# A change to a kernel

A Trainium2 kernel in Tile. Each change is traced through the code before it is run; then its result is given, and at the end why.

## The inputs

From the reference program:

~~~python
D_MODEL = 1024
BATCH = 1
SEQ = 256
DEPTH = 2
HEAD_DIM = 64
N_HEADS = D_MODEL // HEAD_DIM
MIX_WIDTH = N_HEADS * HEAD_DIM
N_MIXERS = 3
Q_BLOCK = 128
ROPE_THETA = 10000.0
EPS = 1e-6
NEG_INF = -1e30
BIG = 1e30
SCALE = HEAD_DIM ** -0.5
NSA_KV_HEADS = 4
NSA_CMP_LEN = 32
NSA_CMP_STRIDE = 16
NSA_SLC_LEN = 64
NSA_TOPK = 16
NSA_WINDOW = 512
NSA_Q_BLOCK = 64
A_IN = MIX_WIDTH + 6 * NSA_KV_HEADS * HEAD_DIM + 3 * N_HEADS + MIX_WIDTH
SWA_KV_HEADS = 2
SWA_WINDOW = 128
B_IN = MIX_WIDTH + 2 * SWA_KV_HEADS * HEAD_DIM + MIX_WIDTH
C_IN = 3 * MIX_WIDTH + N_HEADS + MIX_WIDTH
DEPTH_2 = 1
CHUNK = 64
N_META = 16
QBLK = 128
SB_HEADS = 8
SB_HEAD_DIM = D_MODEL // SB_HEADS
DF_HEADS = 8
DF_HEAD_DIM = D_MODEL // (2 * DF_HEADS)
SB_W = SB_HEADS * SB_HEAD_DIM
DF_QK_W = DF_HEADS * 2 * DF_HEAD_DIM
DF_V_W = DF_HEADS * 2 * DF_HEAD_DIM
IN_W = 3 * SB_W + 2 * DF_QK_W + DF_V_W
D_FF = -(-(8 * D_MODEL) // (3 * 256)) * 256
_drawn_inputs = setup_inputs
def setup_inputs(seed=0):
    out = dict(first_inputs(seed))
    for name, value in second_inputs(seed + 1).items():
        if name != "x":
            out[name + "_2"] = value
    return out
def setup_inputs(seed=0):
    import zlib
    import numpy as np
    out = dict(_drawn_inputs(seed))
    spreads = {}
    factors = {'norm_gains': 6.056,
     'a_q_gain': 8.0,
     'a_k_gain': 8.0,
     'a_cmp_pos': 3.177,
     'b_q_gain': 8.0,
     'b_k_gain': 8.0,
     'b_sinks': 64.0,
     'b_gate_2': 22.488,
     'lam_q1_2': 24.248,
     'subln_g_2': 71.064,
     'meta_2': 8.0,
     'norm_mix_g_2': 8.0,
     'w_gate_2': 4.451,
     'lam_k1_2': 7.657,
     'lam_q2_2': 8.0,
     'lam_k2_2': 8.0,
     'w_br_sb_2': 5.866,
     'norm_ffn_g_2': 8.0,
     'w_ffn_gate_2': 3.647,
     'w_ffn_up_2': 3.422,
     'w_ffn_down_2': 3.42}
    for name, (base, spread) in spreads.items():
        noise = np.random.default_rng([zlib.crc32(name.encode()), seed]).standard_normal(out[name].shape)
        drawn = base * np.exp(spread * noise) if base else spread * noise
        out[name] = jnp.asarray(drawn.astype(out[name].dtype))
    for name, factor in factors.items():
        out[name] = (out[name] * factor).astype(out[name].dtype)
    return out
~~~

## The kernel

This version passes the check below. Parts that the changes do not touch are left out, as marked.

~~~python
import math
from contextlib import ExitStack
import ml_dtypes
import numpy as np
import concourse.bass as bass
import concourse.tile as tile
from concourse import mybir
from concourse._compat import with_exitstack
F32 = mybir.dt.float32
F32R = mybir.dt.float32r
BF = mybir.dt.bfloat16
I32 = mybir.dt.int32
AF = mybir.ActivationFunctionType
OP = mybir.AluOpType
AX = mybir.AxisListType
PSUM = bass.MemoryType.PSUM
P = 128
D = 1024
T = 256
NM = 16
L = T + NM
KT = D // P
EPS = 1e-6
NEG = -1e30
FF = 2816
NF = FF // P
CH = 1024
RSQ = float(0x5F3759DF)
GI = {"q": 0, "kc": 1, "ks": 2, "kw": 3, "bq": 4, "bk": 5}
@with_exitstack
def tile_kernel(ctx: ExitStack, tc: tile.TileContext, A, out, stop=None):
    nc = tc.nc
    V, S, G, TE = nc.vector, nc.scalar, nc.gpsimd, nc.tensor
    cst = ctx.enter_context(tc.tile_pool(name="cst", bufs=1))
    wp = ctx.enter_context(tc.tile_pool(name="wp", bufs=4))
    ap_ = ctx.enter_context(tc.tile_pool(name="act", bufs=3))
    sm = ctx.enter_context(tc.tile_pool(name="small", bufs=2))
    pp = ctx.enter_context(tc.tile_pool(name="pp", bufs=1, space=PSUM))
    ctx.enter_context(tc.manual_schedule())
    def bank(shape=(P, 512)):
        return pp.tile(list(shape), F32, name="a", bufs=7)
    wst = A["wst"]
    NCHUNK = wst.shape[0]
    RAW, AHEAD = 4, 2
    raws, parts_ = [], []
    def load_w():
        i = len(raws)
        if i < NCHUNK:
            raws.append(wp.tile([P, CH], F32, name="wraw", bufs=RAW))
            nc.sync.dma_start(raws[i], wst[i])
    def split_w():
        i = len(parts_)
        if i < NCHUNK:
            hi = wp.tile([P, CH], F32R, name="whi", bufs=3)
            S.activation(hi, raws[i], AF.Copy)
            lo = wp.tile([P, CH], F32R, name="wlo", bufs=3)
            V.tensor_sub(lo, raws[i], hi.bitcast(F32))
            parts_.append((hi, lo))
            raws[i] = None
            load_w()
    wpos = [0]
    def next_w():
        i = wpos[0]
        wpos[0] += 1
        r = parts_[i]
        parts_[i] = None
        return r
    flight = []
    flags = set()
    def spawn(g, prio=5):
        flight.append([prio, g, 9])
    def sweep(lo, hi):
        for it in sorted([f for f in flight if lo <= f[2] < hi], key=lambda f: f[2]):
            try:
                p = next(it[1])
                it[0] = 5 if p is None else p
            except StopIteration:
                flight.remove(it)
    def step(mm=None, *then, split=True):
        for g in then:
            g()
        if mm is not None:
            mm()
        for f in flight:
            f[2] = f[0]
        sweep(0, 1)
        if mm is not None and split:
            split_w()
        sweep(1, 9)
    def drain(n=64):
        while flight and n:
            step()
            n -= 1
    def of(set_):
        return lambda kt: (set_[0][:, kt, :], set_[1][:, kt, :])
    def new_act(n=T):
        return (ap_.tile([P, KT, n], F32R, name="ah"), ap_.tile([P, KT, n], F32R, name="al"))
    def b_chunk(act, ps, k, nk, ncols=512, c0=0):
        def run():
            kts = CH // ncols
            hi, lo = next_w()
            for j in range(kts):
                kt = k * kts + j
                aH, aL = act(kt)
                wh = hi[:, j * ncols:(j + 1) * ncols]
                wl = lo[:, j * ncols:(j + 1) * ncols]
                for t in range(2):
                    o = ps[t][:, :ncols]
                    sl = slice(c0 + t * P, c0 + t * P + P)
                    TE.matmul(o, aH[:, sl], wh, start=kt == 0, stop=False)
                    TE.matmul(o, aH[:, sl], wl, start=False, stop=False)
                    TE.matmul(o, aL[:, sl], wh, start=False, stop=kt == nk - 1)
        return run
    def g_banks():
        return [bank() for _ in range(2)]
    def group_b(act, then=None, nk=KT, ncols=512, c0=0):
        ps = g_banks()
        n = nk // (CH // ncols)
        for k in range(n):
            if k == n - 1 and then is not None:
                step(b_chunk(act, ps, k, nk, ncols, c0))
                then(ps)
            else:
                step(b_chunk(act, ps, k, nk, ncols, c0))
    def a_half(act, o, cols, w, half):
        hi, lo = w
        for kt in range(4 * half, 4 * half + 4):
            aH, aL = act(kt)
            wh = hi[:, kt * P:(kt + 1) * P]
            wl = lo[:, kt * P:(kt + 1) * P]
            TE.matmul(o, wh, aH[:, cols], start=kt == 0, stop=False)
            TE.matmul(o, wh, aL[:, cols], start=False, stop=False)
            TE.matmul(o, wl, aH[:, cols], start=False, stop=kt == KT - 1)
    def a_chunk(act, o, cols):
        def run():
            w = next_w()
            a_half(act, o, cols, w, 0)
            a_half(act, o, cols, w, 1)
        return run
    gT = cst.tile([P, 4, KT], F32, name="gT")
    nc.scalar.dma_start(gT, A["gT"])
    xT = ap_.tile([P, KT, T], F32, name="ah")
# ... lines 143 to 149 left out
    x = cst.tile([P, 2, D], F32, name="x")
# ... lines 151 to 153 left out
    wk_cm = tc.tile_pool(name="wk1", bufs=2)
    wk = wk_cm.__enter__()
    ident = cst.tile([P, P], F32, name="ident")
    nc.gpsimd.dma_start(ident, A["ident"])
    pos_i = cst.tile([P, 2], I32, name="pos_i")
    nc.gpsimd.dma_start(pos_i, A["pos"])
    invf = cst.tile([P, 32], F32, name="invf")
    nc.gpsimd.dma_start(invf, A["invf"].to_broadcast([P, 32]))
    qkg = cst.tile([P, 6, 64], F32, name="qkg")
    nc.gpsimd.dma_start(qkg, A["qkg"][None, :, :].to_broadcast([P, 6, 64]))
    mask = wk.tile([P, 256], F32, name="mask", bufs=1)
    nc.gpsimd.dma_start(mask, A["mask"])
    cpos = cst.tile([P, 2, 16], F32, name="cpos")
    nc.gpsimd.dma_start(cpos, A["cpos"])
    cw1 = ap_.tile([P, 2, 16, 64], F32, name="al")
    cw2 = cst.tile([P, P], F32, name="cw2")
# ... lines 170 to 172 left out
    perm = cst.tile([P, P], F32, name="perm")
    nc.gpsimd.dma_start(perm, A["perm"])
    cm = cst.tile([P, 2, 2, 16], F32, name="cm")
    nc.gpsimd.dma_start(cm, A["cm"])
    gmask = cst.tile([64, 4], F32, name="gmask")
    nc.gpsimd.dma_start(gmask, A["gmask"])
    nc.gpsimd.dma_start(cw1, A["cw1"])
    def rsqrt_into(y, v, t, eng=G):
        eng.tensor_scalar(y.bitcast(I32), v.bitcast(I32), -0.5, RSQ, op0=OP.mult, op1=OP.add)
        for _ in range(3):
            eng.tensor_mul(t, y, y)
            eng.tensor_mul(t, t, v)
            eng.tensor_scalar(t, t, -0.5, 1.5, op0=OP.mult, op1=OP.add)
            eng.tensor_mul(y, y, t)
    def rms(ssq, n, width, keep=None, eng=G):
        v = sm.tile([P, 32], F32, name="rms_v")[:ssq.shape[0], :n]
        t = sm.tile([P, 32], F32, name="rsq_t")[:ssq.shape[0], :n]
        y = keep if keep is not None else sm.tile([P, 32], F32, name="rsq_y")[:ssq.shape[0], :n]
        eng.tensor_scalar(v, ssq, 1.0 / width, EPS, op0=OP.mult, op1=OP.add)
        rsqrt_into(y, v, t, eng)
        return y
    def bcast_row(rstd, dst, n):
        ps = bank()
        TE.matmul(ps[:, :n], rstd.to_broadcast([n, P]), ident[:n, :n], start=True, stop=True)
        V.tensor_copy(dst, ps[:, :n])
    junk = cst.tile([P, 512], BF, name="junk")
    def row_stats(piece, acc):
        S.activation(junk[:, :piece.shape[-1]], piece, AF.Square, accum_out=acc)
# ... lines 201 to 214 left out
    def q_stack(qn, p0, d):
        ps = bank((P, 2, T))
        for j in range(2):
            for t in range(2):
                TE.transpose(ps[:, j, t * P:(t + 1) * P],
                             qn[t][:, (p0 + j) * P:(p0 + j + 1) * P], ident)
        S.activation(d[0:64, :, 0, :], ps[0:64], AF.Copy)
        S.activation(d[64:128, :, 1, :], ps[64:128], AF.Copy)
        V.tensor_sub(d[64:128, :, 0, :], ps[0:64], d[0:64, :, 0, :].bitcast(F32))
        V.tensor_sub(d[0:64, :, 1, :], ps[64:128], d[64:128, :, 1, :].bitcast(F32))
    def k_stack(kn, h, kH, kL):
        ps = bank((P, 2, T))
        for j in range(2):
            for t in range(2):
                TE.transpose(ps[:, j, t * P:(t + 1) * P], kn[t][:, h + j, :], ident)
        S.activation(kH[:, h:h + 2, :], ps, AF.Copy)
        V.tensor_sub(kL[:, h:h + 2, :], ps, kH[:, h:h + 2, :].bitcast(F32))
    def tb(tab, t, a, b):
        return (tab[0][:, t, 0:a, None, :].to_broadcast([P, a, b, 64]),
                tab[1][:, t, 0:a, None, :].to_broadcast([P, a, b, 64]))
    def rope_mul(src, a, b, tab, t, t2):
        cb, sb = tb(tab, t, a, b)
        s4, t4 = (z.rearrange("p (a b d) -> p a b d", a=a, b=b) for z in (src, t2))
        V.tensor_mul(t4[:, :, :, 0:32], s4[:, :, :, 32:64], sb[:, :, :, 0:32])
        V.tensor_mul(t4[:, :, :, 32:64], s4[:, :, :, 0:32], sb[:, :, :, 32:64])
        G.tensor_mul(s4, s4, cb)
    def norm_group(ps, nh, a, b, tab, rs_row, kdst=None, qdst=None):
        n = nh * 64
        ssq = sm.tile([P, 2, 8], F32, name="ssqh")[:, :, :nh]
        ro = []
        for t in range(2):
            ro.append(wk.tile([P, 512], F32, name="qsrc", bufs=5)[:, :n])
            S.activation(ro[t], ps[t], AF.Copy, scale=rs_row[:, t:t + 1])
            sq = wk.tile([P, 512], F32, name="tmp", bufs=2)[:, :n]
            G.tensor_mul(sq, ro[t], ro[t])
            t2 = wk.tile([P, 512], F32, name="tmp", bufs=2)[:, :n]
            rope_mul(ro[t], a, b, tab, t, t2)
            V.tensor_reduce(ssq[:, t, :], sq.rearrange("p (h d) -> p h d", d=64), axis=AX.X, op=OP.add)
            V.tensor_add(ro[t], ro[t], t2)
            yield
        v = sm.tile([P, 2, 8], F32, name="vh")[:, :, :nh]
        y = sm.tile([P, 2, 8], F32, name="yh")[:, :, :nh]
        z = sm.tile([P, 2, 8], F32, name="zh")[:, :, :nh]
        G.tensor_scalar(v, ssq, 1.0 / 64, EPS, op0=OP.mult, op1=OP.add)
        rsqrt_into(y, v, z)
        yield
        res = []
        for t in range(2):
            o3 = ro[t].rearrange("p (h d) -> p h d", d=64)
            if kdst is not None:
                r = wk.tile([P, 8, 2, 64], F32, name="t4k", bufs=2)[:, :nh]
                V.tensor_mul(r, o3[:, :, None, :].to_broadcast([P, nh, 2, 64]),
                             y[:, t, :, None, None].to_broadcast([P, nh, 2, 64]))
                res.append(r.rearrange("p h e d -> p h (e d)"))
            else:
                V.tensor_mul(o3, o3, y[:, t, :, None].to_broadcast([P, nh, 64]))
                res.append(ro[t])
        yield
        if kdst is not None:
            for h in range(0, nh, 2):
                k_stack(res, h, *kdst)
                if h % 4 == 2:
                    yield
        else:
            qst, pair0 = qdst
            for p0 in range(0, nh // 2, 2):
                d = wk.tile([P, 2, 2, T], F32R, name="qst", bufs=4)
                qst[pair0 + p0] = d[:, 0]
                qst[pair0 + p0 + 1] = d[:, 1]
                q_stack(res, p0, d)
                yield
    ssq0 = sm.tile([P, 2, 2], F32, name="ssq0", bufs=1)
    a1 = new_act()
    for kt in range(KT):
# ... lines 289 to 291 left out
        if kt in (1, 3):
            split_w()
    act1 = of(a1)
    rstd = cst.tile([P, 2], F32, name="rstd0")
    hr = cst.tile([P, 2], F32, name="hr0")
    trig = cst.tile([P, 3, 2, 32], F32, name="trig")
    def rope_table(names):
        n = len(names)
        ct = wk.tile([P, 2, n, 64], F32, name="ct%d" % n, bufs=3 - n)
        st = wk.tile([P, 2, n, 64], F32, name="st%d" % n, bufs=3 - n)
# ... lines 302 to 309 left out
        return ct, st
    tabs = {}
    lam = cst.tile([P, 1], F32, name="lam")
    lam_init = 0.8 - 0.6 * math.exp(-0.3 * 0)
    def prepare():
        posf = sm.tile([P, 2], F32, name="rssq")
        G.tensor_copy(posf, pos_i)
        ang = wk.tile([P, 512], F32, name="tmp", bufs=2)[:, 0:128].rearrange("p (a t d) -> p a t d", a=2, t=2)
        rn = wk.tile([P, 512], F32, name="tmp", bufs=2)[:, 0:64].rearrange("p (t d) -> p t d", t=2)
        a0 = ang[:, 0]
        for t in range(2):
            G.tensor_scalar(a0[:, t, :], invf, posf[:, t:t + 1], None, op0=OP.mult)
        MAGIC = 1.5 * 2 ** 23
        c1 = 6.28125
        c2 = float((np.array([2 * math.pi - c1], np.float32).view(np.uint32)
                    & np.uint32(0xFFFFF000)).view(np.float32)[0])
        c3 = float(np.float32(2 * math.pi - c1 - c2))
        G.tensor_scalar(rn, a0, 1.0 / (2 * math.pi), MAGIC, op0=OP.mult, op1=OP.add)
        G.tensor_scalar(rn, rn, -MAGIC, None, op0=OP.add)
        yield
        for c in (c1, c2, c3):
            V.scalar_tensor_tensor(a0, rn, -c, a0, op0=OP.mult, op1=OP.add)
        V.tensor_scalar(ang[:, 1], a0, math.pi / 2, None, op0=OP.add)
        V.tensor_scalar(rn, ang[:, 1], math.pi, -2 * math.pi, op0=OP.is_gt, op1=OP.mult)
        V.tensor_add(ang[:, 1], ang[:, 1], rn)
        pi_lo = float(np.nextafter(np.float32(math.pi), np.float32(0)))
        V.tensor_scalar(ang, ang, pi_lo, -pi_lo, op0=OP.min, op1=OP.max)
        S.activation(trig[:, 0:2], ang, AF.Sin)
        V.tensor_scalar(trig[:, 2], trig[:, 0], -1.0, None, op0=OP.mult)
        tabs["c"] = rope_table([None])
        for t in range(2):
            for cg in range(2):
                row_stats(x[:, t, cg * 512:(cg + 1) * 512], ssq0[:, cg, t:t + 1])
        yield
        r = sm.tile([P, 2], F32, name="rssq")
        G.tensor_add(r, ssq0[:, 0, :], ssq0[:, 1, :])
        rms(r, 2, D, keep=rstd)
        G.tensor_scalar(hr, rstd, 0.5, None, op0=OP.mult)
        yield
        tabs["k"] = rope_table(["ks", "kw"])
        tabs["q"] = rope_table(["q"])
        lamv = wk.tile([P, 4, 64], F32, name="sm_f", bufs=1)
        nc.sync.dma_start(lamv, A["lamv"][None, :, :].to_broadcast([P, 4, 64]))
        for _ in range(4):
            yield
        lv = lamv.rearrange("p (a b) d -> p a b d", b=2)
        lp = lv[:, :, 0, :]
        G.tensor_mul(lp, lp, lv[:, :, 1, :])
        ls = sm.tile([P, 2], F32, name="rssq")
        V.tensor_reduce(ls, lp, axis=AX.X, op=OP.add)
        S.activation(ls, ls, AF.Exp)
        G.tensor_sub(lam, ls[:, 0:1], ls[:, 1:2])
        G.tensor_scalar(lam, lam, lam_init, None, op0=OP.add)
    kH = wk.tile([P, 8, T], F32R, name="kH", bufs=1)
    kL = wk.tile([P, 8, T], F32R, name="kL", bufs=1)
    VS = wk.tile([P, 2, 512], F32, name="VS", bufs=1)
    kcH = wk.tile([P, 64], F32R, name="kcH", bufs=1)
    kcL = wk.tile([P, 64], F32R, name="kcL", bufs=1)
    vbd = wk.tile([64, 4, 64], F32, name="vbd", bufs=1)
    gate = cst.tile([P, 2, 3, 16], F32, name="gate")
    def compress(ps):
        kv = []
        for t in range(2):
            o = wk.tile([P, 512], F32, name="qsrc", bufs=5)
            S.activation(o, ps[t], AF.Copy, scale=rstd[:, t:t + 1])
            t2 = wk.tile([P, 512], F32, name="tmp", bufs=2)[:, :256]
            rope_mul(o[:, :256], 1, 4, tabs["c"], t, t2)
            V.tensor_add(o[:, :256], o[:, :256], t2)
            kv.append(o)
        yield
        blks = []
        for kind in range(2):
# ... lines 382 to 386 left out
            kt2 = wk.tile([P, 4, P], F32, name="tmp", bufs=2)
# ... lines 388 to 396 left out
            blk = wk.tile([P, 16, 64], F32, name="t4k", bufs=2)
            G.memset(blk, 0.0)
            b4 = blk.rearrange("p j (g c) -> p g c j", g=4)
            for g in range(4):
                for h in range(2):
                    src = kt2[:, g, 8 * h:8 * h + 120].rearrange("p (c j) -> p c j", j=8)
                    G.tensor_add(b4[:, g, 0:15, 8 * h:8 * h + 8], src,
                                 cpos[:, kind, None, 8 * h:8 * h + 8].to_broadcast([P, 15, 8]))
            blks.append(blk)
            yield
        yield
        hid = bank()
        for kind in range(2):
            for j in range(16):
                TE.matmul(hid[0:64, kind * 64:kind * 64 + 64], blks[kind][:, j, :], cw1[:, kind, j, :],
                          start=j == 0, stop=j == 15)
        h0 = wk.tile([64, P], F32, name="h0", bufs=1)
        h1 = wk.tile([64, P], F32, name="h1", bufs=1)
        V.tensor_copy(h0, hid[0:64, 0:P])
        V.tensor_mul(h1, h0, h0)
        V.tensor_scalar(h1, h1, 0.044715, 1.0, op0=OP.mult, op1=OP.add)
        V.tensor_mul(h1, h1, h0)
        yield
        S.activation(h1, h1, AF.Tanh, scale=math.sqrt(2.0 / math.pi))
        V.tensor_scalar(h1, h1, 0.5, 0.5, op0=OP.mult, op1=OP.add)
        V.tensor_mul(h1, h1, h0)
        yield
        pt = bank()
        TE.transpose(pt[:, 0:64], h1, ident[0:64, 0:64])
        hT = wk.tile([P, 64], F32, name="sm_f", bufs=1)
        V.tensor_copy(hT, pt[:, 0:64])
        yield
        pt = bank()
        TE.matmul(pt[0:64, 0:P], hT, cw2, start=True, stop=True)
        V.tensor_copy(h1, pt[0:64, 0:P])
        cssq = sm.tile([64, 2], F32, name="oss")[:, 0:1]
        S.activation(h0[:, 0:64], h1[:, 0:64], AF.Square, accum_out=cssq)
        crs = rms(cssq, 1, 64)
        for g in range(4):
            V.tensor_scalar(vbd[:, g, :], h1[:, 64:128], gmask[:, g:g + 1], None, op0=OP.mult)
        yield
        yield
        kcd = wk.tile([64, 2, 64], F32, name="sm_f", bufs=1)
        for e in range(2):
            V.scalar_tensor_tensor(kcd[:, e, :], h1[:, 0:64], crs, qkg[0:64, GI["kc"], :],
                                   op0=OP.mult, op1=OP.mult)
        yield
        pt = bank()
        TE.transpose(pt[:, 0:64], kcd.rearrange("p e d -> p (e d)"), ident[0:64, 0:64])
        V.tensor_copy(kcH, pt[:, 0:64])
        V.tensor_sub(kcL, pt[:, 0:64], kcH.bitcast(F32))
        flags.add("compress")
    def values(ps):
        for t in range(2):
            S.activation(VS[:, t, :], ps[t], AF.Copy, scale=rstd[:, t:t + 1])
        flags.add("values")
        yield
    def branch_gates(pz):
        gl = wk.tile([48, T], F32, name="sm_f", bufs=1)
        S.activation(gl, pz[0:48, 0:T], AF.Copy)
        yield
        pt = bank()
        for t in range(2):
            TE.transpose(pt[:, 48 * t:48 * t + 48], gl[:, t * P:(t + 1) * P], ident[0:48, 0:48])
            S.activation(gate[:, t].rearrange("p b h -> p (b h)"), pt[:, 48 * t:48 * t + 48], AF.Tanh,
                         scale=hr[:, t:t + 1])
        G.tensor_scalar(gate, gate, 0.5, 0.5, op0=OP.mult, op1=OP.add)
        flags.add("gates")
        yield
    PcT = {}
    def cmp_attend(half):
        while not {"compress", "gates"} <= flags or not all(4 * half + j in qst for j in range(4)):
            yield
        pc = bank((P, 2, 4, 2, 16))
        for h in range(8 * half, 8 * half + 8):
            g, r = divmod(h, 4)
            q = qst[h // 2][:, h % 2, :]
            for t in range(2):
                o = pc[:, t, r, g - 2 * half, :]
                TE.matmul(o, q[:, t * P:(t + 1) * P], kcH[:, g * 16:g * 16 + 16],
                          start=h == 8 * half and t == 0, stop=False, skip_group_check=True)
                TE.matmul(o, q[:, t * P:(t + 1) * P], kcL[:, g * 16:g * 16 + 16], start=False,
                          stop=h == 8 * half + 7 and t == 1, skip_group_check=True)
        s = wk.tile([P, 2, 8, 16], F32, name="cs", bufs=1)
        pc4 = pc.rearrange("p t r g c -> p t (r g) c")
        cmb = [cm[:, i, :, None, :].to_broadcast([P, 2, 8, 16]) for i in range(2)]
        V.tensor_add(s, pc4, cmb[0])
        mx = sm.tile([P, 2, 8], F32, name="cmx", bufs=1)
        V.tensor_reduce(mx, s, axis=AX.X, op=OP.max)
        G.tensor_sub(s, s, mx[:, :, :, None].to_broadcast([P, 2, 8, 16]))
        yield
        S.activation(s, s, AF.Exp, scale=0.125)
        ss = sm.tile([P, 2, 8], F32, name="css", bufs=1)
        V.tensor_reduce(ss, s, axis=AX.X, op=OP.add)
        V.reciprocal(ss, ss)
        gv = gate[:, :, 0, 8 * half:8 * half + 8].rearrange("p t (g r) -> p t r g", g=2)
        ssv = ss.rearrange("p t (r g) -> p t r g", g=2)
        V.tensor_mul(ssv, ssv, gv)
        G.tensor_mul(s, s, cmb[1])
        pz_ = wk.tile([P, 2, 4, 64], F32, name="pcz", bufs=1)
        G.memset(pz_, 0.0)
        for t in range(2):
            G.tensor_mul(pz_[:, t, :, 32 * half:32 * half + 32].rearrange("p r (g c) -> p r g c", g=2),
                         s[:, t].rearrange("p (r g) c -> p r g c", g=2),
                         ssv[:, t, :, :, None].to_broadcast([P, 4, 2, 16]))
        yield
        while half and unit["pv"] < 8:
            yield
        d = wk.tile([64, 4, T], F32, name="pcT", bufs=1)
        for r0 in range(0, 4, 2):
            pt = bank((P, 2, T))
            for j in range(2):
                for t in range(2):
                    TE.transpose(pt[0:64, j, t * P:(t + 1) * P], pz_[:, t, r0 + j, :], ident)
            S.activation(d[:, r0:r0 + 2, :], pt[0:64], AF.Copy)
        PcT[half] = d
        yield
    pos, unit = {}, {"sc": 0, "tr": 0, "pv": 0, "n": 0}
    def attend(u, lanes, score, m2, dst, cmp_h=None, sink=None):
        mx = sm.tile([P, 2, 2], F32, name="mx", bufs=3)
        nm = sm.tile([P, 2, 2], F32, name="nm", bufs=3)
        su = sm.tile([P, 2, 2], F32, name="su", bufs=3)
        pr = {}
        for t in range(2):
# ... lines 521 to 523 left out
            pr[t] = wk.tile([P, 2, nk], F32, name="pr_%d" % t, bufs=3)
# ... lines 525 to 528 left out
        if sink is not None:
            sk = sm.tile([P, 2, 2], F32, name="sk", bufs=3)
# ... lines 531 to 557 left out
        for b in range(2):
# ... lines 559 to 562 left out
            pT.append(wk.tile([P, 384], F32, name="pT", bufs=3))
            S.activation(pT[b], tp[:, 0:384], AF.Copy)
        yield 2
        while unit["pv"] != u or (cmp_h is not None and ("values" not in flags or cmp_h // 8 not in PcT)):
            yield 2
        unit["pv"] += 1
        for b, (vals, half, pair, first, last) in enumerate(lanes):
            if pair not in pos:
                pos[pair] = pp.tile([P, T], F32, name="pv", bufs=1)
# ... lines 572 to 577 left out
        if half == 1:
            ob = wk.tile([P, T], F32, name="ob", bufs=3)
# ... lines 580 to 583 left out
            f = wk.tile([P, T], F32, name="sm_f", bufs=1)
# ... lines 585 to 589 left out
    def starter(make, ready, total):
        def go():
            u = unit["n"]
            if u < total and ready(u) and unit["tr"] >= u - 2:
                spawn(make(u), 4)
                unit["n"] += 1
        return go
    def z_row(rstd):
        row = wk.tile([P, T], F32, name="rowb", bufs=1)
        for t in range(2):
            bcast_row(rstd[:, t:t + 1], row[:, t * P:(t + 1) * P], P)
        return row
    def silu_z(pz, row, f):
        zt = wk.tile([P, 2, T], F32, name="qsrc", bufs=5)
        V.tensor_mul(zt, pz, row[:, None, :].to_broadcast([P, 2, T]))
        sz = wk.tile([P, 2, T], F32, name="sz", bufs=3)
        S.activation(sz, zt, AF.Tanh, scale=0.5)
        G.tensor_scalar(zt, zt, 0.5, None, op0=OP.mult)
        V.scalar_tensor_tensor(sz, sz, 1.0, zt, op0=OP.add, op1=OP.mult)
        yield
        szs[f] = sz[:, 0, :]
        szs[f + 1] = sz[:, 1, :]
    def z_pair(act, row, f):
        pz = bank((P, 2, T))
        for j in range(2):
            step(a_chunk(act, pz[:, j, :], slice(0, T)))
        spawn(silu_z(pz, row, f))
    def residual(ps, cg, ssq):
        for t in range(2):
            xs = x[:, t, cg * 512:(cg + 1) * 512]
            V.tensor_add(xs, ps[t], xs)
            row_stats(xs, ssq[:, cg, t:t + 1])
    def finish_rows(ssq, keep, tiles=(0, 1)):
        v = sm.tile([P, 2], F32, name="fr_v")
        w = sm.tile([P, 2], F32, name="fr_w")
        c = slice(tiles[0], tiles[-1] + 1)
        V.tensor_add(v[:, c], ssq[:, 0, c], ssq[:, 1, c])
        V.tensor_scalar(v[:, c], v[:, c], 1.0 / D, EPS, op0=OP.mult, op1=OP.add)
        V.tensor_scalar(keep[:, c].bitcast(I32), v[:, c].bitcast(I32), -0.5, RSQ, op0=OP.mult, op1=OP.add)
        V.tensor_scalar(v[:, c], v[:, c], -0.5, None, op0=OP.mult)
        for _ in range(3):
            for t in tiles:
                k = keep[:, t:t + 1]
                V.scalar_tensor_tensor(w[:, t:t + 1], k, k, v[:, t:t + 1], op0=OP.mult, op1=OP.mult)
            for t in tiles:
                k = keep[:, t:t + 1]
                V.scalar_tensor_tensor(k, w[:, t:t + 1], 1.5, k, op0=OP.add, op1=OP.mult)
    def after_proj(ps, cg, ssq, nxt, gidx, c0, keep):
        residual(ps, cg, ssq)
        if cg == 1:
            finish_rows(ssq, keep)
        yield
        to_feat(x, cg, nxt, lambda kt: gT[:, gidx, kt:kt + 1], c0)
        yield
    OUT_ORDER = ((0, 0), (0, 1), (1, 0), (1, 1), (0, 2), (1, 2), (0, 3), (1, 3))
    def out_proj(act, nxt, gidx, c0=0, before=None):
        ssq = sm.tile([P, 2, 2], F32, name="ssq")
        keep = sm.tile([P, 2], F32, name="rstd", bufs=3)
        ps = [g_banks(), g_banks()]
        for cg, k in OUT_ORDER:
            if before is not None:
                before(cg, k)
            if k == 3:
                step(b_chunk(act, ps[cg], k, KT),
                     lambda: spawn(after_proj(ps[cg], cg, ssq, nxt, gidx, c0, keep)))
            else:
                step(b_chunk(act, ps[cg], k, KT))
        return keep
    qst, szs, pairs_done = {}, {}, set()
    spawn(prepare())
    group_b(act1, lambda ps: spawn(compress(ps)))
    group_b(act1, lambda ps: spawn(norm_group(ps, 8, 2, 4, tabs["k"], rstd, kdst=(kH, kL))))
    group_b(act1, lambda ps: spawn(norm_group(ps, 8, 1, 8, tabs["q"], rstd, qdst=(qst, 0))))
    group_b(act1, lambda ps: spawn(norm_group(ps, 8, 1, 8, tabs["q"], rstd, qdst=(qst, 4))))
    pz = bank()
    step(a_chunk(act1, pz[:, 0:T], slice(0, T)))
    spawn(branch_gates(pz))
    og = new_act()
    kHv = kH.rearrange("p (b g) t -> p b g t", b=2)
    kLv = kL.rearrange("p (b g) t -> p b g t", b=2)
    def head1(h):
        g, q = h // 4, qst[h // 2][:, h % 2, :]
        def score(t, nk, pv):
            TE.matmul(pv, q[:, t * P:(t + 1) * P], kHv[:, :, g, 0:nk], start=True, stop=False)
            TE.matmul(pv, q[:, t * P:(t + 1) * P], kLv[:, :, g, 0:nk], start=False, stop=True)
        lanes = [(lambda t, b=b: VS[:, t, b * 256 + g * 64:b * 256 + g * 64 + 64], h % 2, h // 2, b == 0, False)
                 for b in range(2)]
        return attend(h, lanes, score, mask, og, cmp_h=h)
    start1 = starter(head1, lambda u: u // 2 in qst, 16)
    rowb = z_row(rstd)
    spawn(cmp_attend(0))
    ps = g_banks()
    for k in range(4):
        step(b_chunk(act1, ps, k, KT), start1)
    spawn(values(ps))
    def z1(f):
        pz = bank((P, 2, T))
        for j in range(2):
            step(a_chunk(act1, pz[:, j, :], slice(0, T)), start1)
        spawn(silu_z(pz, rowb, f))
    z1(0)
    z1(2)
    spawn(cmp_attend(1))
    z1(4)
    z1(6)
    a2 = new_act()
    def before(start):
        def go(cg, k):
            start()
            while not {2 * k, 2 * k + 1} <= pairs_done:
                step(None, start)
        return go
    rstd1 = out_proj(of(og), a2, 1, before=before(start1))
    if stop == "nsa":
        drain()
        nc.sync.dma_start(out.rearrange("o (t p) d -> p (o t) d", p=P), x)
        wk_cm.__exit__(None, None, None)
        return
    tabs["bk"] = rope_table(["bk"])
    tabs["bq"] = rope_table(["bq"])
    sinkb = cst.tile([P, 16], F32, name="sinkb")
    nc.gpsimd.dma_start(sinkb, A["sinks"].to_broadcast([P, 16]))
    maskw = wk.tile([P, 256], F32, name="mask", bufs=1)
    nc.gpsimd.dma_start(maskw, A["maskw"])
    mT = wk.tile([P, KT, NM], F32, name="mT", bufs=1)
    nc.gpsimd.dma_start(mT, A["metaT"])
    bH = wk.tile([P, 2, T], F32R, name="kH", bufs=1)
    bL = wk.tile([P, 2, T], F32R, name="kL", bufs=1)
    VB = wk.tile([P, 2, P], F32, name="VS", bufs=1)
    act2 = of(a2)
    qst.clear()
    szs.clear()
    pairs_done.clear()
    unit.update(sc=0, tr=0, pv=0, n=0)
    row = cst.tile([P, L], F32, name="row")
    xn = new_act(L)
    def first2(ps):
        spawn(norm_group([p[:, 0:P] for p in ps], 2, 1, 2, tabs["bk"], rstd1, kdst=(bH, bL)))
        for t in range(2):
            S.activation(VB[:, t, :], ps[t][:, P:2 * P], AF.Copy, scale=rstd1[:, t:t + 1])
        spawn(norm_group([p[:, 2 * P:4 * P] for p in ps], 4, 1, 4, tabs["bq"], rstd1, qdst=(qst, 0)))
    def meta_part():
        mf = wk.tile([P, KT, NM], F32, name="mf", bufs=1)
        G.tensor_mul(mf, mT, gT[:, 2, :, None].to_broadcast([P, KT, NM]))
        G.tensor_copy(xn[0][:, :, 0:NM], mf)
        G.tensor_sub(xn[1][:, :, 0:NM], mf, xn[0][:, :, 0:NM].bitcast(F32))
        sq = wk.tile([P, KT, NM], F32, name="mf", bufs=1)
        G.tensor_mul(sq, mT, mT)
        one = wk.tile([P, P], F32, name="sm_f", bufs=1)
        G.memset(one, 1.0)
        yield
        yield
# ... lines 742 to 744 left out
        mssq = sm.tile([P, NM], F32, name="mssq", bufs=1)
        V.tensor_copy(mssq, pt[:, 0:NM])
        rms(mssq, NM, D, keep=row[:, 0:NM])
        yield
    og2 = new_act()
    def pair2(i):
        g = i // 4
        def score(t, nk, pv):
            for e in range(2):
                q = qst[i][:, e, t * P:(t + 1) * P]
                TE.matmul(pv[:, e, :], q, bH[:, g, 0:nk], start=e == 0, stop=False, skip_group_check=True)
                TE.matmul(pv[:, e, :], q, bL[:, g, 0:nk], start=False, stop=e == 1, skip_group_check=True)
        lanes = [(lambda t: VB[:, t, g * 64:g * 64 + 64], e, i, True, True) for e in range(2)]
        return attend(i, lanes, score, maskw, og2, sink=sinkb[:, 2 * i:2 * i + 2])
    start2 = starter(pair2, lambda u: u in qst, 8)
    group_b(act2, first2)
    rowb = z_row(rstd1)
    spawn(meta_part())
    group_b(act2, lambda ps: spawn(norm_group(ps, 8, 1, 8, tabs["bq"], rstd1, qdst=(qst, 2))))
    ps = g_banks()
    for k in range(2):
        step(b_chunk(act2, ps, k, KT, 256), start2)
    spawn(norm_group([p[:, 0:256] for p in ps], 4, 1, 4, tabs["bq"], rstd1, qdst=(qst, 6)))
    def z2(f):
        pz = bank((P, 2, T))
        for j in range(2):
            step(a_chunk(act2, pz[:, j, :], slice(0, T)), start2)
        spawn(silu_z(pz, rowb, f))
    for f in range(0, 8, 2):
# ... lines 774 to 781 left out
    wk_cm = tc.tile_pool(name="wk2", bufs=2, reuse_waits="tile")
    wk = wk_cm.__enter__()
    ntri = wk.tile([P, P], F32, name="ntri", bufs=1)
    nc.sync.dma_start(ntri, A["ntri"])
    none_ = wk.tile([P, P], F32, name="none", bufs=1)
    G.memset(none_, -1.0)
    cb = wk.tile([P, 368], BF, name="cb", bufs=1)
    nc.sync.dma_start(cb, A["cb"])
    sbmb, identb = cb[:, 0:240], cb[:, 240:368]
    distm = wk.tile([P, 416], F32, name="distm", bufs=1)
    nc.sync.dma_start(distm, A["distm"])
    subg = wk.tile([P, 1], F32, name="subg", bufs=1)
    nc.sync.dma_start(subg, A["subg"])
    rowq = wk.tile([P, T], F32, name="rowq", bufs=1)
    def rows_part():
        for t in range(2):
            bcast_row(rstd2[:, t:t + 1], row[:, NM + t * P:NM + (t + 1) * P], P)
        G.tensor_scalar(rowq, row[:, NM:L], P ** -0.5, None, op0=OP.mult)
        yield
    feats, tails = {}, {}
    def scaled(pz, rowb, n):
        f = wk.tile([P, L], F32, name="feat", bufs=3)[:, :n]
        V.tensor_mul(f, pz[:, :n], rowb)
        return f
    def key_part(key, pz, rowb, n, tag, ends):
        f = scaled(pz, rowb, n)
        if ends:
            e = wk.tile([P, NM], F32, name=tag + "e", bufs=4)
            G.tensor_copy(e, f[:, n - NM:n])
            tails[key] = e
        h = wk.tile([P, L], F32R, name=tag + "h", bufs=4)[:, :n]
        l = wk.tile([P, L], F32R, name=tag + "l", bufs=4)[:, :n]
        S.activation(h, f, AF.Copy)
        G.tensor_sub(l, f, h.bitcast(F32))
        feats[key] = (h, l)
        yield
    def value_part(key, pz):
# ... lines 819 to 824 left out
        v = wk.tile([P, 2, P], F32, name="fv", bufs=4)
        v2 = wk.tile([NM, P], F32, name="fv2", bufs=4)
# ... lines 827 to 833 left out
    def sb_ends(p):
        keys = [(n, 2 * p + j) for j in range(2) for n in ("sk", "sq")]
        while not all(k in tails for k in keys):
# ... lines 837 to 844 left out
        t2 = wk.tile([NM, 2, NM], F32, name="t2", bufs=2)
# ... lines 846 to 849 left out
        sp2 = wk.tile([NM, 2, NM], F32, name="sp2", bufs=2)
        V.scalar_tensor_tensor(sp2, z2, 0.0, t2, op0=OP.max, op1=OP.add)
        TE.matmul(z2, ntri[0:NM, 0:NM], sp2, start=False, stop=True, skip_group_check=True)
        ae = wk.tile([NM, 2, NM], F32, name="ae", bufs=2)
# ... lines 854 to 857 left out
    def sb_head(h):
        kh, kl = feats.pop(("sk", h))
        qh, ql = feats.pop(("sq", h))
        z = bank()[:, 0:400]
        for i, (o, kc, qc) in enumerate(((z[:, 0:T], slice(0, P), slice(0, T)),
                                         (z[:, T:400], slice(P, 2 * P), slice(112, T)))):
            TE.matmul(o, kh[:, kc], qh[:, qc], start=i == 0, stop=False, skip_group_check=True)
            TE.matmul(o, kh[:, kc], ql[:, qc], start=False, stop=False, skip_group_check=True)
# ... lines 866 to 868 left out
        a = wk.tile([P, 416], F32, name="a416", bufs=4)[:, :400]
# ... lines 870 to 873 left out
        sp = wk.tile([P, 416], F32, name="a416", bufs=4)[:, :400]
# ... lines 875 to 889 left out
        po = pp.tile([P, T], F32, name="pv", bufs=1)
# ... lines 891 to 897 left out
    def zero_part():
        for i in range(2):
            hz = wk.tile([P, 2, T], F32R, name="qzh%d" % i, bufs=1)
            lz = wk.tile([P, 2, T], F32R, name="qzl%d" % i, bufs=1)
            if i == 0:
                zero = wk.tile([P, T], F32, name="zero", bufs=1)
# ... lines 904 to 910 left out
    def df_query(h, pz):
        f = scaled(pz, row[:, NM:L], T)
        hz, lz = qz[h % 2]
        for e in range(2):
            sl = slice(64 * e, 64 * e + 64)
            S.activation(hz[sl, e, :], f[sl], AF.Copy)
            G.tensor_sub(lz[sl, e, :], f[sl], hz[sl, e, :].bitcast(F32))
        feats["dq", h] = (hz, lz)
        yield
    def df_head(h):
        kh, kl = feats.pop(("dk", h))
        hz, lz = feats.pop(("dq", h))
        bias = wk.tile([P, 416], F32, name="a416", bufs=4)
        G.tensor_scalar(bias, distm, 8.0 * 2.0 ** -(h + 1), None, op0=OP.mult)
        yield 4
        mx = sm.tile([P, 2, 2], F32, name="mx", bufs=3)
        nm = sm.tile([P, 2, 2], F32, name="nm", bufs=3)
        su = sm.tile([P, 2, 2], F32, name="su", bufs=3)
        ex = {}
        for t in range(2):
            nk, b0 = (144, 0) if t == 0 else (L, 144)
            for e in range(2):
                o = bank()[:, :nk]
                c = slice(t * P, (t + 1) * P)
                TE.matmul(o, hz[:, e, c], kh[:, :nk], start=True, stop=False)
                TE.matmul(o, hz[:, e, c], kl[:, :nk], start=False, stop=False)
                TE.matmul(o, lz[:, e, c], kh[:, :nk], start=False, stop=True)
                ex[t, e] = wk.tile([P, nk], F32, name="ex%d%d" % (t, e), bufs=2)
# ... lines 939 to 959 left out
        wT = wk.tile([P, 384], F32, name="wT", bufs=2)
# ... lines 961 to 964 left out
        wT2 = wk.tile([NM, 2 * P], F32, name="wT2", bufs=2)
# ... lines 966 to 970 left out
        od = pp.tile([P, 2, P], F32, name="pv", bufs=1)
# ... lines 972 to 976 left out
        on = wk.tile([P, 2, P], F32, name="on", bufs=2)
        S.activation(on, od, AF.Copy)
        yield
        oss = sm.tile([P, 2], F32, name="oss")
# ... lines 981 to 999 left out
    def pump():
        wait_[0] -= 1
        if jobs and wait_[0] <= 0 and jobs[0][0] in feats and jobs[0][1] in feats:
            a_, b_, f, h = jobs.pop(0)
            if f is sb_head and h % 2 == 0:
                spawn(sb_ends(h // 2), 4)
            spawn(f(h), 4)
            wait_[0] = 3
    held = []
    def a_block(cols, n, part, lead=None):
        if lead is None:
            pz = bank()
            step(a_chunk(actn, pz[:, :n], cols), pump)
        else:
            pz, w, hold = lead
            step(lambda: a_half(actn, pz[:, :n], cols, w, 1), pump)
            if hold:
                held.append(part(pz))
# ... lines 1018 to 1022 left out
    actn = of(xn)
    full, own = slice(0, L), slice(NM, L)
    lead = [(bank(), next_w()) for _ in range(2)]
    for pz, w in lead:
        def mm(pz=pz, w=w):
            a_half(actn, pz[:, :L], full, w, 0)
        step(mm, split=False)
    G.tensor_scalar(subg, subg, 1.0 - lam_init, None, op0=OP.mult)
    lead = [(pz, w, i == 0) for i, (pz, w) in enumerate(lead)]
    nc.scalar.preload_act_table_set("natural_log_exp_and_others")
    for p in range(4):
        for h in (2 * p, 2 * p + 1):
            a_block(full, L, lambda pz: key_part(("sk", h), pz, row, L, "k", True), lead.pop(0) if lead else None)
        for h in (2 * p, 2 * p + 1):
            a_block(own, T, lambda pz: key_part(("sq", h), pz, rowq, T, "q", True))
        for h in (2 * p, 2 * p + 1):
            a_block(full, L, lambda pz: value_part(("sv", h), pz))
        if p == 0:
            spawn(zero_part())
    for h in range(8):
        a_block(full, L, lambda pz: key_part(("dk", h), pz, row, L, "k", False))
        a_block(own, T, lambda pz: df_query(h, pz))
        a_block(full, L, lambda pz: value_part(("dv", h), pz))
    gt = wk.tile([P, 2, 2 * D], F32, name="gt", bufs=1)
    def gate_part(ps, cg, bg):
        for t in range(2):
            V.scalar_tensor_tensor(gt[:, t, cg * 512:(cg + 1) * 512], ps[t], rstd2[:, t:t + 1], bg,
                                   op0=OP.mult, op1=OP.add)
        yield
    for cg in range(4):
        bg = wk.tile([P, 512], F32, name="bg", bufs=2)
        nc.gpsimd.dma_start(bg, A["bgate"][:, cg * 512:(cg + 1) * 512].to_broadcast([P, 512]))
        ps = g_banks()
        for k in range(4):
            step(b_chunk(actn, ps, k, KT, c0=NM), pump)
        spawn(gate_part(ps, cg, bg))
    def tanh_part():
        while len(df_done) < 8:
            yield
        for cg in range(4):
            for t in range(2):
                sl = gt[:, t, cg * 512:(cg + 1) * 512]
                S.activation(sl, sl, AF.Tanh, scale=0.5)
            if cg % 2 == 1:
                yield
        flags.add("tanh")
    spawn(tanh_part())
    def ysb_part(ps, cg):
        while "tanh" not in flags:
            yield
        for t in range(2):
            g = gt[:, t, cg * 512:(cg + 1) * 512]
            V.scalar_tensor_tensor(g, g, 1.0, ps[t], op0=OP.add, op1=OP.mult)
        yield
    mg = new_act()
    def ydf_part(ps, cg):
        for t in range(2):
            g0 = gt[:, t, cg * 512:(cg + 1) * 512]
            g1 = gt[:, t, D + cg * 512:D + (cg + 1) * 512]
            V.scalar_tensor_tensor(g1, g1, 1.0, ps[t], op0=OP.add, op1=OP.mult)
            V.tensor_add(g0, g0, g1)
        yield
        to_feat(gt, cg, mg, lambda kt: 0.5)
        yield
    for cg in range(2):
        group_b(of(osb), lambda ps: spawn(ysb_part(ps, cg)))
    for cg in range(2):
        ps = g_banks()
        for k in range(4):
            if k == 3:
                step(b_chunk(of(odf), ps, k, KT), lambda: spawn(ydf_part(ps, cg)))
            else:
                step(b_chunk(of(odf), ps, k, KT))
    hn = new_act()
    rstd3 = out_proj(of(mg), hn, 3)
# ... lines 1098 to 1103 left out
    wk = ctx.enter_context(tc.tile_pool(name="wk3", bufs=2, reuse_waits="tile"))
    ps = g_banks()
    for k in range(2):
        step(b_chunk(of(hn), ps, k, KT))
    fing = wk.tile([P, D], F32, name="fing", bufs=1)
    nc.gpsimd.dma_start(fing, A["fing"].to_broadcast([P, D]))
    hr3 = sm.tile([P, 2], F32, name="hr3", bufs=1)
    G.tensor_scalar(hr3, rstd3, 0.5, None, op0=OP.mult)
    c3_ = sm.tile([P, 2], F32, name="c3", bufs=1)
    G.tensor_mul(c3_, rstd3, hr3)
    aT = [new_act() for _ in range(2)]
    aT.append((wk.tile([P, KT, T], F32R, name="ah3", bufs=1), wk.tile([P, KT, T], F32R, name="al3", bufs=1)))
    def silu_part(ps, i):
        th = []
        for t in range(2):
            v = wk.tile([P, 256], F32, name="th", bufs=4)
# ... lines 1120 to 1133 left out
    for i in range(11):
        if i > 0:
            ps = g_banks()
        for k in range(2 if i == 0 else 0, 4):
            step(b_chunk(of(hn), ps, k, KT))
        spawn(silu_part(ps, i))
    ssq = sm.tile([P, 2, 2], F32, name="ssq")
    acta = lambda kt: of(aT[kt // KT])(kt % KT)
    for cg in range(2):
        ps = g_banks()
        for k in range(11):
            step(b_chunk(acta, ps, k, NF))
        residual(ps, cg, ssq)
    drain()
    r = sm.tile([P, 2], F32, name="rstd", bufs=3)
    finish_rows(ssq, r)
    for t in range(2):
        y = wk.tile([P, D], F32, name="y")
        V.scalar_tensor_tensor(y, x[:, t, :], r[:, t:t + 1], fing, op0=OP.mult, op1=OP.mult)
        nc.sync.dma_start(out[0, t * P:(t + 1) * P, :], y)
def _chunks(w):
    k, n = w.shape
    kts = CH // n
    return np.ascontiguousarray(w.reshape(k // P // kts, kts, P, n).transpose(0, 2, 1, 3)).reshape(-1, P, CH)
def _layout(i):
# ... lines 1159 to 1163 left out
    a["xT"] = np.ascontiguousarray(x.T.reshape(KT, P, T).transpose(1, 0, 2))
    meta = np.asarray(i["meta_2"])
    a["metaT"] = np.ascontiguousarray(meta.T.reshape(KT, P, NM).transpose(1, 0, 2))
    a["pos"] = np.ascontiguousarray(np.asarray(i["positions"])[0].reshape(2, P).T.astype(np.int32))
    g = np.stack([np.asarray(i["norm_gains"])[0], np.asarray(i["norm_gains"])[1],
                  np.asarray(i["norm_mix_g_2"])[0], np.asarray(i["norm_ffn_g_2"])[0]])
    a["gT"] = np.ascontiguousarray(g.reshape(4, KT, P).transpose(2, 0, 1))
    a["qkg"] = np.concatenate([np.asarray(i["a_q_gain"]), np.asarray(i["a_k_gain"])[0],
                               np.asarray(i["b_q_gain"]), np.asarray(i["b_k_gain"])], 0)
    cp = np.asarray(i["a_cmp_pos"])[0]
    a["cpos"] = np.ascontiguousarray(cp.reshape(2, 16, 2, 64).transpose(2, 3, 0, 1).reshape(P, 2, 16))
    w1 = np.asarray(i["a_cmp_w1"])[0].reshape(2, 16, 2, 64, 64)
    a["cw1"] = np.ascontiguousarray(w1.transpose(2, 3, 0, 1, 4).reshape(P, 2, 16, 64))
    a["cw2"] = np.ascontiguousarray(np.asarray(i["a_cmp_w2"])[0])
    a["sinks"] = np.asarray(i["b_sinks"])
    a["lamv"] = np.concatenate([np.asarray(i[n]) for n in ("lam_q1_2", "lam_k1_2", "lam_q2_2", "lam_k2_2")], 0)
    a["subg"] = np.ascontiguousarray(np.asarray(i["subln_g_2"])[0][:, None])
    a["bgate"] = np.asarray(i["b_gate_2"])
    a["fing"] = np.asarray(i["norm_final_g_2"])[None, :]
    a["ident"] = np.eye(P, dtype=f)
    inv = (10000.0 ** (-np.arange(32, dtype=np.float64) * 2.0 / 64)).astype(f)
    a["invf"] = inv[None, :]
    q, k = np.arange(P)[:, None], np.arange(P)[None, :]
    a["mask"] = np.concatenate([np.zeros((P, P)), np.where(k <= q, 0.0, NEG)], 1).astype(f)
    a["maskw"] = np.concatenate([np.where(k > q, 0.0, NEG), np.where(k <= q, 0.0, NEG)], 1).astype(f)
    pm = np.zeros((P, P), f)
    pm[np.arange(P), (np.arange(P) % 2) * 64 + np.arange(P) // 2] = 1.0
    a["perm"] = pm
    t = np.arange(T).reshape(2, P).T[:, :, None]
    c = np.arange(16)[None, None, :]
    ok = (16 * c + 31 <= t) & (c < 15)
    a["cm"] = np.ascontiguousarray(np.stack([np.where(ok, 0.0, NEG), np.where(ok, 1.0, 0.0)], 1).astype(f))
    r = np.arange(64)
    a["gmask"] = ((r[:, None] // 16 == np.arange(4)[None, :]) & (r[:, None] % 16 < 15)).astype(f)
    a["ntri"] = np.where(q >= k, -1.0, 0.0).astype(f)
    c112 = np.arange(112)[None, :]
    sbm = np.concatenate([np.where(q >= 16 + c112, NEG, 0.0), np.where(q >= k, NEG, 0.0)], 1).astype(f)
    sbm[0:NM, P - NM:P] = np.where(np.arange(NM)[:, None] >= np.arange(NM)[None, :], NEG, 0.0)
    a["cb"] = np.concatenate([sbm, np.eye(P)], 1).astype(ml_dtypes.bfloat16)
    pos = np.arange(L)
    cid = np.where(pos < NM, 0, (pos - NM) // 64 + 1)
    parts = []
    for t_, nk in ((0, 144), (1, L)):
        qp = NM + t_ * P + np.arange(P)
        d = -np.abs(qp[:, None] - pos[None, :nk]).astype(f)
        parts.append(np.where(cid[None, :nk] <= cid[qp][:, None], d, -1e32))
    a["distm"] = np.concatenate(parts, 1).astype(f)
    ws = []
    aw = np.asarray(i["a_w_in"])[0]
    cols = lambda w, *rs: np.concatenate([w[:, lo:hi] for lo, hi in rs], 1)
    def put(w):
        ws.append(_chunks(w))
    def put_out(w):
        c = [_chunks(w[:, 512 * j:512 * j + 512]) for j in range(2)]
        for cg, k in ((0, 0), (0, 1), (1, 0), (1, 1), (0, 2), (1, 2), (0, 3), (1, 3)):
            ws.append(c[cg][k:k + 1])
    put(aw[:, 1024:1536])
    put(cols(aw, (1536, 1792), (2048, 2304)))
    put(aw[:, 0:512])
    put(aw[:, 512:1024])
    put(np.concatenate([aw[:, 2560:2608], np.zeros((D, 80), f)], 1))
    put(cols(aw, (1792, 2048), (2304, 2560)))
    for j in range(8):
        put(aw[:, 2608 + j * P:2608 + (j + 1) * P])
    put_out(np.asarray(i["a_w_out"])[0])
    bw = np.asarray(i["b_w_in"])[0]
    put(cols(bw, (1024, 1280), (0, 256)))
    put(bw[:, 256:768])
    put(bw[:, 768:1024])
    for j in range(8):
        put(bw[:, 1280 + j * P:1280 + (j + 1) * P])
    put_out(np.asarray(i["b_w_out"])[0])
    w2 = np.asarray(i["w_in_2"])[0]
    blkc = lambda b: w2[:, b * P:(b + 1) * P]
    for pair in range(4):
        for base in (8, 0, 16):
            for h in range(2):
                put(blkc(base + 2 * pair + h))
    for h in range(8):
        for base in (32, 24, 40):
            put(blkc(base + h))
    for nm in ("w_gate_2", "w_br_sb_2", "w_br_df_2"):
        w = np.asarray(i[nm])[0]
        for c_ in range(w.shape[1] // 512):
            put(w[:, c_ * 512:(c_ + 1) * 512])
    put_out(np.asarray(i["w_out_2"])[0])
    wg, wu = np.asarray(i["w_ffn_gate_2"])[0], np.asarray(i["w_ffn_up_2"])[0]
    for c_ in range(11):
        put(np.concatenate([wg[:, c_ * 256:(c_ + 1) * 256], wu[:, c_ * 256:(c_ + 1) * 256]], 1))
    wd = np.asarray(i["w_ffn_down_2"])[0]
    put(wd[:, 0:512])
    put(wd[:, 512:1024])
    a["wst"] = np.concatenate(ws, 0)
    return {k: np.ascontiguousarray(v) for k, v in a.items()}
def kernel(**inputs):
    import concourse.bacc as _bacc
    from concourse.bass_utils import run_bass_kernel_spmd as _run
    lay = _layout(inputs)
    nc = _bacc.Bacc("TRN2", target_bir_lowering=False, num_devices=1)
    arrays, args = {}, {}
    for name, a in lay.items():
        arrays[f"in_{name}_dram"] = a
        args[name] = nc.dram_tensor(f"in_{name}_dram", a.shape, mybir.dt.from_np(a.dtype), kind="ExternalInput").ap()
    out = nc.dram_tensor("out_0_dram", (1, T, D), F32, kind="ExternalOutput").ap()
    with tile.TileContext(nc) as tc:
        tile_kernel(tc, args, out)
    r = _run(nc, [arrays], core_ids=[0])
    return r.results[0]["out_0_dram"]
~~~

## The check

Each version is built for the chip and then run in the instruction-level simulator with its race detector on. The run must end, and the outputs must be finite and agree with the reference within bounds. A version can fail by a data race, a semaphore race, a deadlock, NaN or inf, wrong values, a read of memory that it has not written, or a refusal by the build. The simulator fills memory that was never written with NaN and refuses most reads of bytes that still belong to an earlier tile. Tile gives a tile its slot at its first write; tiles of one tag take their slots in the order in which the code first writes them, while other ready work may be reordered; a deadlock over slots is found when the kernel is built. The race detector takes semaphore waits and drains, with what follows from them, as order. Queue order serves between TensorE's matmuls and transposes, except in the row-tile case below; on another engine it does not order a compute instruction's write after an earlier compute instruction's read, whatever the distance. It also counts as data races, when nothing orders them, two engines on one PSUM bank and 32-partition quadrant, reads included; two matmuls from different row tiles of one tiling mode into one bank and quadrant; and two Pool instructions in which different Q7 cores both read or both write the same 16 partitions, the cores being counted from each operand's start partition. A wait on an engine's compute instruction covers its earlier compute instructions. Most reads of SBUF or PSUM bytes last written under another tensor's name are refused, padding included.

## Change 1, to the kernel above

~~~diff
--- before.py
+++ after.py
@@ -656,14 +656,6 @@
                 step(b_chunk(act, ps[cg], k, KT))
         return keep
     qst, szs, pairs_done = {}, {}, set()
-    spawn(prepare())
-    group_b(act1, lambda ps: spawn(compress(ps)))
-    group_b(act1, lambda ps: spawn(norm_group(ps, 8, 2, 4, tabs["k"], rstd, kdst=(kH, kL))))
-    group_b(act1, lambda ps: spawn(norm_group(ps, 8, 1, 8, tabs["q"], rstd, qdst=(qst, 0))))
-    group_b(act1, lambda ps: spawn(norm_group(ps, 8, 1, 8, tabs["q"], rstd, qdst=(qst, 4))))
-    pz = bank()
-    step(a_chunk(act1, pz[:, 0:T], slice(0, T)))
-    spawn(branch_gates(pz))
     og = new_act()
     kHv = kH.rearrange("p (b g) t -> p b g t", b=2)
     kLv = kL.rearrange("p (b g) t -> p b g t", b=2)
@@ -676,12 +668,20 @@
                  for b in range(2)]
         return attend(h, lanes, score, mask, og, cmp_h=h)
     start1 = starter(head1, lambda u: u // 2 in qst, 16)
+    spawn(prepare())
+    group_b(act1, lambda ps: spawn(compress(ps)))
+    pz = bank()
+    step(a_chunk(act1, pz[:, 0:T], slice(0, T)))
+    spawn(branch_gates(pz))
+    group_b(act1, lambda ps: spawn(norm_group(ps, 8, 2, 4, tabs["k"], rstd, kdst=(kH, kL))))
+    group_b(act1, lambda ps: spawn(values(ps)))
+    group_b(act1, lambda ps: spawn(norm_group(ps, 8, 1, 8, tabs["q"], rstd, qdst=(qst, 0))))
     rowb = z_row(rstd)
     spawn(cmp_attend(0))
     ps = g_banks()
     for k in range(4):
         step(b_chunk(act1, ps, k, KT), start1)
-    spawn(values(ps))
+    spawn(norm_group(ps, 8, 1, 8, tabs["q"], rstd, qdst=(qst, 4)))
     def z1(f):
         pz = bank((P, 2, T))
         for j in range(2):
@@ -1218,11 +1218,11 @@
         for cg, k in ((0, 0), (0, 1), (1, 0), (1, 1), (0, 2), (1, 2), (0, 3), (1, 3)):
             ws.append(c[cg][k:k + 1])
     put(aw[:, 1024:1536])
+    put(np.concatenate([aw[:, 2560:2608], np.zeros((D, 80), f)], 1))
     put(cols(aw, (1536, 1792), (2048, 2304)))
+    put(cols(aw, (1792, 2048), (2304, 2560)))
     put(aw[:, 0:512])
     put(aw[:, 512:1024])
-    put(np.concatenate([aw[:, 2560:2608], np.zeros((D, 80), f)], 1))
-    put(cols(aw, (1792, 2048), (2304, 2560)))
     for j in range(8):
         put(aw[:, 2608 + j * P:2608 + (j + 1) * P])
     put_out(np.asarray(i["a_w_out"])[0])
~~~

### Trace

1. The hunks, in order.
   - Hunk 1 removes `spawn(prepare())`, four `group_b` calls and the gate block from before `og = new_act()`.
   - Hunk 2 puts them back after `start1`: prepare, compress group, gate chunk with `branch_gates`, k group, values group, q group 0. The group at `start1` now feeds q group 4 in place of `values`. Touched: bank tag "a", and wk tags "sm_f", "qsrc", "tmp", "t4k", "qst".
   - Hunk 3 reorders the `put` calls in `_layout`.

2. Do chunks still meet their consumers? New consumption is compress 4 chunks, gates 1, k 4, values 4, q0 4, q4 4. New packing is `1024:1536` (4), gate columns (1), `1536..`/`2048..` (4), `1792..`/`2304..` (4), `0:512` (4), `512:1024` (4). Both total 21 in the same order, so the weights match.

3. Are the names bound early enough? `og`, `kHv` and `head1` need `kH`, `kL`, `VS` and `mask`, all made earlier, and `head1` runs late. `branch_gates` reads `hr`, written in prepare's third segment. `tabs["k"]` is evaluated when the k lambda fires, after prepare's fourth segment. Closed.

4. When does each generator run? `spawn` puts an entry in `flight`; the next `step` resets `f[2]` and resumes it once. Steps are counted from the first chunk of the compress group.
   - prepare: step 1 to its first yield, step 2 the tables, step 3 `rms` and `hr`, step 4 `tabs["k"]`, `tabs["q"]`, then `lamv = wk.tile(... name="sm_f", bufs=1)` and its DMA.
   - `for _ in range(4): yield` yields at steps 4, 5, 6 and 7. The reads, `G.tensor_mul(lp, lp, ...)` and `V.tensor_reduce(ls, lp, ...)`, are issued at step 8. prepare is printed whole, and `rope_table` returns a pair, so it adds no yield here.

5. When does `gl` come? The gate chunk is step 5 and `spawn(branch_gates(pz))` follows it. At step 6 it executes `gl = wk.tile([48, T], F32, name="sm_f", bufs=1)` and `S.activation(gl, ...)`. At step 7 it issues the two transposes of `gl`. Before the change this spawn came after 17 steps, so `gl` was first written at step 18, long after step 8.

6. Can `gl` have a slot at step 6? Tag "sm_f" has one slot, taken by `lamv` at step 4. `lamv` is released only after its last accessor, the `V.tensor_reduce` of step 8. So the activation into `gl` waits for that reduce.

7. Can the reduce run while ScalarE is held at `gl`? Follow the queues under `tc.manual_schedule()`, taken as issue in written order.
   - Step 7 calls `split_w`: `S.activation(hi, raws[i], AF.Copy)` stands behind `gl` on ScalarE, a strict FIFO by the Trainium skill's TensorE page.
   - The same call issues `V.tensor_sub(lo, raws[i], hi.bitcast(F32))`, which waits for that `hi`. VectorE is strict FIFO too.
   - Step 8's `V.tensor_reduce(ls, lp, ...)` stands behind this subtract.
   The chain is `gl` → reduce of `lamv` → subtract → `hi` → `gl`. It is a cycle. It needs none of the omitted lines in `compress`; those could only add further links.

8. Might splitting have run out, so that step 7 issues none? At least two splits precede step 1, and steps 1 to 6 add one each. `NCHUNK` is well over a hundred chunks, so step 7 does split. The cycle stands.

9. Does another "sm_f" user get between? `hT` in `compress` comes no earlier than step 11 by the printed yields, after `lamv`. Nothing frees the slot before step 6.

10. Remaining places. `values` writes `VS` before any head reads it, gated by `flags`. `qst` keys 4 to 7 arrive later, but `start1` tests `u // 2 in qst` and `cmp_attend(1)` waits for its four. These close.

11. Weighing: layout and data flow agree, and no new operand is illegal. The moved `branch_gates` asks for the single "sm_f" slot at step 6 while `lamv`, taken at step 4, is last read at step 8, and the reader sits behind work that the waiting ScalarE write holds back. The forecast is a deadlock over slots, found at build before any value is produced. The remaining doubt is whether the scheduler may move the later `lamv` reads ahead.

Verdict before the run: it deadlocks (chance of passing: 6 in 100).

### Result

The version deadlocked.

~~~text
DeadlockException: Deadlock detected!
Tile wraw_364 (needed by I-365, InstDMACopy from kernel.py::50) is waiting for a slot of tag 'wraw' (without tag= or offset=, a tile's tag is its name) of pool 'wp' (bufs=4); all of that tag's slots are held by wraw_207, wraw_244, wraw_281, wraw_330.
Tile sm_f_386 (needed by I-387, InstActivation from kernel.py::456) is waiting for a slot of tag 'sm_f' (without tag= or offset=, a tile's tag is its name) of pool 'wk1' (bufs=1); all of that tag's slots are held by sm_f_299.
If the tiles on a line above must be live at the same time, raise bufs= for their tag or give some of them another tag.
  line 1268, in kernel: with tile.TileContext(nc) as tc:
~~~

## Trying a fix

Steps 5 to 7 found it: sm_f_386, needed by I-387, is `gl`; holder sm_f_299 is `lamv`. wraw_364's reload for I-365 is stalled behind the splits. The repair can free "sm_f" for `gl`; tag "cs", equally large and first needed in `cmp_attend`, can carry `lamv`.

~~~diff
--- before.py
+++ after.py
@@ -349,5 +349,5 @@
         tabs["k"] = rope_table(["ks", "kw"])
         tabs["q"] = rope_table(["q"])
-        lamv = wk.tile([P, 4, 64], F32, name="sm_f", bufs=1)
+        lamv = wk.tile([P, 4, 64], F32, name="cs", bufs=1)
         nc.sync.dma_start(lamv, A["lamv"][None, :, :].to_broadcast([P, 4, 64]))
         for _ in range(4):
~~~

`lamv` is last read at step 8, and `cmp_attend(0)` first writes "cs" after step 21, since it needs the first q group. `gl` then takes an empty "sm_f" slot and is read at step 7, before `hT`. Both "cs" tiles hold 256 fp32 values per partition, so no space is added. The risk left is a second shortage, likely of banks, where q group 4's norms now overlap the first heads, whose lines are partly left out. Chance of passing: 85 in 100.

The patched version passed the check.

The run confirms that moving `lamv` off "sm_f" removes the stall; the patched version was not run on a chip. The patch cures the fault and keeps the whole change. It ties `s` in `cmp_attend` to the reads of `lamv`, which are written well before it. A tag of its own for `lamv` would avoid that at 1 KiB per partition. "stalled behind the splits" is a reading: the message names only the holders of the slots. The feared bank shortage did not occur.

## Why change 1 failed

The deciding rule is the slot rule, from the code and the message: with `bufs=1`, a tile's first write waits for the last use of the tile before it. The Trainium skill's TensorE page calls the ScalarE and VectorE queues strict FIFO. In written order the split of step 7 joins them: `hi` stands behind `gl` on ScalarE, and the subtract that reads `hi` stands ahead of the reduce of `lamv` on VectorE. So that last use came behind the waiting write. In the earlier kernel 17 steps preceded the spawn of `branch_gates`, so `lamv` had been read long before `gl` was written.

On a chip. The build stops while the instructions are being ordered, so no program exists and nothing reaches a chip.

The trace in hindsight. Steps 4 to 7 decided it and hold when recounted from the printed yields. The 21 chunks in step 2 match in order, and `hT` at step 11 agrees with the printed yields, though lines of `compress` are left out.

The trace did not foresee the "wraw" line; it followed only the "sm_f" wait. The doubt left in step 11, that the scheduler might move the `lamv` reads ahead, is settled for this build: it did not save the version. The trace named no second fault, and the patched version showed none.

To carry over. When a generator's spawn is moved earlier in a hand-ordered Tile kernel, count the steps at which it first writes each tag whose slots may all be taken and at which the tile whose slot it needs is last used, including uses deferred by bare yields in another generator. A last use written after that first write is only a wait, unless it also depends on the waiting write, directly or through other work (by data, the queues, the order of a tag or another tag's slot, for example); then it is a deadlock.
